# A change to a kernel

A Trainium2 kernel in Tile. Each change is traced through the code before it is run; then its result is given, and at the end why.

## The inputs

From the reference program:

~~~python
D_MODEL = 1024
BATCH = 1
SEQ = 1024
DEPTH = 1
DEC_BATCH = 8
DEC_SEQ = 4
PAST_LEN = 4096
PAGE_SIZE = 128
GROUP_WIDTH = D_MODEL // 2
MIX_WIDTH = 4 * GROUP_WIDTH
CONV_W = 4
GDN_HEADS = 4
GDN_DK = GROUP_WIDTH // GDN_HEADS
GDN_DV = GDN_DK
GDN_CHUNK = 64
SSD_HEADS = 8
SSD_P = GROUP_WIDTH // SSD_HEADS
SSD_GROUPS = 2
SSD_N = 64
SSD_CHUNK = 64
FOX_HEADS = 8
FOX_DH = GROUP_WIDTH // FOX_HEADS
FOX_BLOCK = 128
MEM_LEN = 256
MEM_HEADS = 4
MEM_DH = GROUP_WIDTH // MEM_HEADS
GDN_QKV = 3 * GROUP_WIDTH
SSD_XBC = GROUP_WIDTH + 2 * SSD_GROUPS * SSD_N
FOX_QKV = 3 * GROUP_WIDTH
IN_SPLITS = (GDN_QKV, GDN_HEADS, GDN_HEADS, GROUP_WIDTH,
             SSD_XBC, SSD_HEADS, GROUP_WIDTH,
             FOX_QKV, FOX_HEADS, GROUP_WIDTH,
             GROUP_WIDTH, GROUP_WIDTH)
N_IN = sum(IN_SPLITS)
DEEPNORM_ALPHA = (2 * DEPTH) ** 0.25
DEEPNORM_BETA = (8 * DEPTH) ** -0.25
EPS = 1e-6
NEG_BIG = -1e30
kernel_name = "hymba_gdn_ssd_fox_memory_deepnorm_step"
~~~

The reference program's inputs, by name, type and shape:

~~~text
x_prompt: float32 [1, 1024, 1024]
x_sample: float32 [8, 4, 1024]
state_gdn_conv: float32 [1, 8, 3, 1536]
state_gdn: float32 [1, 8, 4, 128, 128]
state_ssd_conv: float32 [1, 8, 3, 768]
state_ssd: float32 [1, 8, 8, 64, 64]
cache_fox_k: float32 [1, 320, 128, 8, 64]
cache_fox_v: float32 [1, 320, 128, 8, 64]
cache_fox_logf: float32 [1, 320, 128, 8]
cache_mem_k: float32 [1, 8, 256, 4, 128]
cache_mem_v: float32 [1, 8, 256, 4, 128]
page_table: int32 [8, 32]
mem_prompt: float32 [1, 256, 1024]
w_in: float32 [1, 1024, 6424]
gdn_conv_w: float32 [1, 4, 1536]
gdn_conv_b: float32 [1, 1536]
gdn_a_log: float32 [1, 4]
gdn_dt_bias: float32 [1, 4]
gdn_norm_w: float32 [1, 128]
ssd_conv_w: float32 [1, 4, 768]
ssd_conv_b: float32 [1, 768]
ssd_a_log: float32 [1, 8]
ssd_dt_bias: float32 [1, 8]
ssd_d: float32 [1, 8]
ssd_norm_w: float32 [1, 512]
fox_f_bias: float32 [1, 8]
w_mem_kv: float32 [1, 1024, 1024]
w_out: float32 [1, 2048, 1024]
ln_g: float32 [1, 1024]
ln_b: float32 [1, 1024]
~~~

## The kernel

This version passes the check below. Parts that the changes do not touch are left out, as marked.

~~~python
from contextlib import ExitStack, nullcontext
import numpy as np
import concourse.bacc as bacc
import concourse.bass as bass
import concourse.tile as tile
from concourse import mybir
from concourse.bass_utils import run_bass_kernel_spmd
F32 = mybir.dt.float32
F32R = mybir.dt.float32r
BF16 = mybir.dt.bfloat16
I32 = mybir.dt.int32
U32 = mybir.dt.uint32
# ... lines 13 to 15 left out
PSUM = bass.MemoryType.PSUM
DRAM = bass.MemoryType.DRAM
T = 1024
# ... lines 19 to 21 left out
KD = 8
JW = 352
# ... lines 24 to 34 left out
NM, NF = 2, 2
KC = 2
NA, NW = 2, 2
KO = (8, 0)
MARK = (0, 0, 1, 1, 2, 2, 3, 3, 4, 4)
_C = {}
def _const_packs():
# ... lines 42 to 51 left out
    sb = p // 4 == f // 4
# ... lines 53 to 107 left out
def run(gen):
    for _ in gen:
        pass
# ... lines 111 to 133 left out
def _bc(ap, n):
    s = list(ap.shape)
    return ap.unsqueeze(len(s)).to_broadcast(s + [n])
class K:
    def __init__(self, tc, I, O, ctx):
        self.tc, self.nc, self.I, self.O, self.ctx = tc, tc.nc, I, O, ctx
# ... lines 140 to 145 left out
    def c(self, name, rows=128):
        pk, a, b = _C[name]
        return self.C[pk][:rows, a:b]
    def load_const(self, pk, pool, eng=None):
# ... lines 150 to 152 left out
    def pool(self, name, bufs=1, space=None, ctx=None, side=None):
        kw = {"reuse_waits": "tile"} if space is None else {"space": space}
        if side:
            kw["side"] = side
        return (ctx or self.ctx).enter_context(self.tc.tile_pool(name=name, bufs=bufs, **kw))
    def g(self, name):
        pool, tag, bufs = self.bank[_TAG[name]]
        return pool.tile([128, 512], F32, tag=tag, name=name, bufs=bufs)
    def psum(self, name, ctx, side=None, **tags):
        kw = {"side": side} if side else {}
        pool = ctx.enter_context(self.tc.tile_pool(name=name, bufs=1, space=PSUM, reuse_waits="tile", **kw))
        for t, n in tags.items():
            self.bank[t] = (pool, t, n)
    def copy(self, out, in_, eng=None):
        if eng is None:
            eng = "sv"[self.n_evac % 2]
            self.n_evac += 1
        if eng == "s":
            self.nc.scalar.copy(out, in_)
        else:
            self.nc.vector.tensor_copy(out, in_)
    def tr(self, out, in_, n=128):
        self.nc.tensor.transpose(out, in_, self.c("ident", n)[:, :n])
    def setup(self):
        nc, I = self.nc, self.I
        cp = self.cp = self.pool("const")
        dr = self.dr = self.pool("dram", space=DRAM)
        self.bank = {}
# ... lines 181 to 184 left out
        self.pv = cp.tile([128, 95], F32, name="pv")
# ... lines 186 to 203 left out
        self.mixD = [d(f"mixD{g}", 128, 4, T) for g in range(4)]
# ... lines 205 to 208 left out
        nc, I = self.nc, self.I
# ... lines 210 to 217 left out
    def start(self, mem):
# ... lines 219 to 221 left out
        W, rows, P = [], [], [[self.g(f"i{3 * t + j}")[:, :JW] for j in range(3)] for t in range(2)]
# ... lines 223 to 225 left out
        for k in range(KD):
            r = self.row_tile("xr")[:, :TT]
            if k == 0:
                w0 = self.I["w_in"][_TILES["cq0"]]
                wr = self.row_tile("mrow")[:, :KD * 128].rearrange("p (k c) -> p k c", k=KD)
                W.append([self.mx.tile([128, KD, 128], F32R, tag="m" + p, name="m" + p, bufs=NM) for p in "hl"])
# ... lines 232 to 269 left out
        return self.st.tile([128, UW], dtype, tag="row", name=name, bufs=self.nrow)
# ... lines 271 to 281 left out
        (eng or self.se).tensor_tensor(out=l, in0=r, in1=h.bitcast(F32), op=ALU.subtract)
# ... lines 283 to 299 left out
    def projt(self, name, evac, W=None):
# ... lines 301 to 314 left out
    def small(self):
# ... lines 316 to 326 left out
        bias = self.sv[:, 0:20]
# ... lines 328 to 358 left out
        mr = w.tile([128, 20], F32, tag="mr", name="mr", bufs=1)
# ... lines 360 to 366 left out
        gam = self.gam = cp.tile([128, 9, 20], F32, name="gam")
# ... lines 368 to 370 left out
        E = w.tile([128, 8, 8], F32, tag="E", name="E", bufs=1)
# ... lines 372 to 378 left out
        p2 = self.g("cs2")
# ... lines 380 to 415 left out
    def row(self, c, out, eng=None):
        return (eng or self.nc.sync).dma_start(out, self.gS[8 * c:8 * c + 8, :].rearrange("n t -> (n t)").unsqueeze(0).to_broadcast([128, T]))
    def fox_qk(self, which, hp, W=None, done=None):
# ... lines 419 to 460 left out
    def fox(self, hp, ended):
# ... lines 462 to 465 left out
        for h2 in range(2):
            hd = 2 * hp + h2
            a = slice(64 * h2, 64 * h2 + 64)
            q1, k1, k2 = (fx.tile([128, T], F32R, tag=n, name=n, bufs=2) for n in ("q1", "k1", "k2"))
# ... lines 470 to 482 left out
            for m in range(4):
                pair = (2 * m, 2 * m + 1)
                mns, Ss = {}, {}
                for qt in pair:
# ... lines 487 to 489 left out
                    for i, (c0, c1) in enumerate(ch):
                        p = self.g("fs")
                        S = Ss[qt, i] = fx.tile([128, 512], F32, tag="S", name="S", bufs=4)
                        w = c1 - c0
                        w2 = max(w, 256)
                        last = c1 == n
# ... lines 496 to 499 left out
                        nc.vector.tensor_tensor_reduce(out=S[:, :w], in0=p[:, :w], in1=cB[:, c0:c1], op0=ALU.add, op1=ALU.min,
                                                       scale=1.0, scalar=3e38, accum_out=mn[:, i:i + 1])
# ... lines 502 to 509 left out
                for i in range(len(ch)):
                    nb = {qt: min(4, qt + 1 - 4 * i) for qt in pair}
# ... lines 512 to 544 left out
            rr = fx.tile([128, 512], F32, tag="S", name="rr", bufs=4)
# ... lines 546 to 553 left out
    def decode(self):
        nc, I, dp = self.nc, self.I, self.dp
# ... lines 556 to 572 left out
        for gr in range(2):
            ix = dp.tile([128, 32], I32, tag="ix", name="ix", bufs=2)
            nc.scalar.dma_start(ix, I["pt"][4 * gr:4 * gr + 4, :].unsqueeze(1).to_broadcast([4, 32, 32]))
            nc.vector.tensor_scalar(out=ix, in0=ix, scalar1=8.0, scalar2=self.c("hcol"), op0=ALU.mult, op1=ALU.add)
            st = [None, None, None, dp.tile([128, 512], F32, name=f"Oacc{gr}")]
            for j in range(32):
# ... lines 579 to 581 left out
                cb = dp.tile([128, 128], F32, tag="cb", name="cb", bufs=3)
                nc.vector.tensor_tensor_scan(out=cb, data0=lf, data1=self.zcol.to_broadcast([128, 128]),
                                             initial=0.0 if j == 0 else st[2], op0=ALU.add, op1=ALU.add)
                st[2] = cb[:, 127:128]
                kv = [self.page(gr * 4 + b, j) for b in range(4)]
                self.decode_block(QD, gr, st, cb, 128, lambda hp, b: kv[b][:, hp * 128:(hp + 1) * 128], lambda b: kv[b][:, 512:1024])
                yield
            last = dp.tile([128, 1], F32, name=f"last{gr}")
            nc.vector.tensor_copy(last, st[2])
            cb = dp.tile([128, NS], F32, name=f"cnew{gr}")
            nc.vector.scalar_tensor_tensor(out=cb, in0=cn, scalar=last, in1=self.c(f"dnew{gr}"), op0=ALU.add, op1=ALU.add)
            state.append((st, cb))
        for gr in range(2):
            st, cb = state[gr]
            self.decode_block(QD, gr, st, cb, NS, lambda hp, b: self.ks[:, hp, :], lambda b: self.vs)
# ... lines 597 to 600 left out
            nc.vector.scalar_tensor_tensor(out=w.rearrange("p (h d) -> p h d", d=64), in0=w.rearrange("p (h d) -> p h d", d=64),
                                           scalar=r1, in1=_bc(self.c("dmask"), 64), op0=ALU.mult, op1=ALU.mult)
# ... lines 603 to 606 left out
            self.tr(p[:, 0:128], o2.rearrange("p a d -> p (a d)"))
            pv = p[:, 0:128].rearrange("p (b h t) -> p h b t", b=4, h=8)
            for hp in range(4):
                for h2 in range(2):
                    r = slice(64 * h2, 64 * h2 + 64)
                    c = slice(16 * gr, 16 * gr + 16)
                    nc.vector.tensor_tensor(out=self.ms[r, 8 + hp, c].rearrange("p (b t) -> p b t", t=4), in0=pv[r, 2 * hp + h2],
                                            in1=self.gs[r, 8 + hp, c].rearrange("p (b t) -> p b t", t=4), op=ALU.mult)
            yield
    def decode_block(self, QD, gr, st, cb, n, key, value):
# ... lines 617 to 623 left out
        S = dp.tile([128, 128], F32, tag="dS", name="dS", bufs=3)
        mb = dp.tile([128, 4], F32, tag="dmb", name="dmb", bufs=6)
        nc.vector.tensor_tensor_reduce(out=S[:, 0:n], in0=ps[:, 0:n], in1=cb, op0=ALU.add, op1=ALU.min, scale=1.0, scalar=3e38,
                                       accum_out=mb[:, 0:1])
        if m is not None:
            nc.vector.tensor_tensor(out=mb[:, 0:1], in0=mb[:, 0:1], in1=m, op=ALU.min)
            nc.scalar.activation(out=mb[:, 1:2], in_=m, func=AF.Exp, scale=-1.0, bias=mb[:, 0:1])
        nc.scalar.activation(out=S[:, 0:n], in_=S[:, 0:n], func=AF.Exp, scale=-1.0, bias=mb[:, 0:1], accum_out=mb[:, 2:3])
# ... lines 632 to 635 left out
        self.tr(pt[:n, 0:128], S[:, 0:n])
        P = dp.tile([128, 128], F32, tag="dP", name="dP", bufs=3)
        nc.scalar.copy(P[:n], pt[:n, 0:128])
# ... lines 639 to 646 left out
    def page(self, b, j):
        nc = self.nc
        t = self.dp.tile([128, 1024], F32, tag="pg", name="pg", bufs=self.npg)
        after = self.tc.issue_after(self.pages[-4].ins) if len(self.pages) >= 4 else nullcontext()
# ... lines 651 to 654 left out
    def mem(self):
# ... lines 656 to 659 left out
        for a in range(2):
# ... lines 661 to 663 left out
            nc.scalar.copy(h[:, k, :], r)
            nc.vector.tensor_tensor(out=l[:, k, :], in0=r, in1=h[:, k, :].bitcast(F32), op=ALU.subtract)
        W = [self.load_w(self.I["w_mem"][0], mem=True)]
        yield
        for i in range(8):
            if i < 7:
                W.append(self.load_w(self.I["w_mem"][i + 1], mem=True))
            t = mx.tile([128, 256], F32, tag="mt", name="mt", bufs=2)
            yield from self.proj_g(None, lambda j, o, ps: self.copy(t, ps), xh=h, xl=l, width=256, jw=256,
                                   W=W[i])
# ... lines 674 to 676 left out
            else:
                nc.scalar.dma_start(O["mvT"][:, i - 4, :], t)
                p = self.g("mv")
                for m in range(2):
                    self.tr(p[:, m * 128:(m + 1) * 128], t[:, m * 128:(m + 1) * 128])
                t = mx.tile([128, 256], F32, tag="mt", name="mvt", bufs=2)
                self.copy(t, p[:, 0:256])
# ... lines 684 to 695 left out
    def cross(self, h):
# ... lines 697 to 707 left out
        for a in range(2):
            PT = dm.tile([128, 2, 512], F32, tag="PT", name="PT", bufs=2)
            for b2 in range(2):
# ... lines 711 to 716 left out
                P = dm.tile([128, 512], F32, tag="P", name="P", bufs=2)
                for b in range(2):
                    n = 4 * a + 2 * b2 + b
                    s = slice(b * 256, (b + 1) * 256)
                    nc.scalar.activation(out=P[:, s], in_=p[:, s], func=AF.Exp, scale=-1.0, bias=mn[:, b:b + 1], accum_out=rs[:, n:n + 1])
                pT = self.g("cT")
                for m in range(2):
                    for b in range(2):
                        self.tr(pT[:, (2 * m + b) * 128:(2 * m + b + 1) * 128], P[:, b * 256 + m * 128:b * 256 + (m + 1) * 128])
                self.copy(PT[:, :, b2 * 256:(b2 + 1) * 256], pT.rearrange("p (m c) -> p m c", m=2))
# ... lines 727 to 734 left out
        for a in range(2):
            p = self.g("cr")
            for b in range(4):
                n = 4 * a + b
                self.tr(p[:, b * 128:(b + 1) * 128], rs[:, n:n + 1].to_broadcast([128, 128]))
            s = slice(512 * a, 512 * a + 512)
            nc.vector.tensor_tensor(out=g2[:, s], in0=p, in1=g2[:, s], op=ALU.mult)
        nc.scalar.dma_start(self.mixD[3][:, h, :], g2)
    def bexpand(self, pool, src, name, tag, eng, bufs=1):
# ... lines 744 to 746 left out
        for b in range(8):
            eng.tensor_copy(t[:, b, :, 4 * b:4 * b + 4], src[:, :, 4 * b:4 * b + 4])
        return t
    def cross_sample(self):
        nc, dm, I = self.nc, self.dm, self.I
# ... lines 752 to 761 left out
        P = dm.tile([128, 512], F32, tag="P", name="xP", bufs=2)
        nc.vector.tensor_reduce(out=mn, in_=ps[:, 0:256], axis=AX.X, op=ALU.min)
        nc.scalar.activation(out=P[:, 0:256], in_=ps[:, 0:256], func=AF.Exp, scale=-1.0, bias=mn, accum_out=rs)
# ... lines 765 to 767 left out
        for m in range(2):
            self.tr(pT[:, m * 128:(m + 1) * 128], P[:, m * 128:(m + 1) * 128])
# ... lines 770 to 780 left out
        on = dm.tile([128, 128], F32, name="xon")
        nc.vector.tensor_scalar(out=on, in0=o[:, 0:128], scalar1=rs, scalar2=None, op0=ALU.mult)
        p = self.g("zot")
        self.tr(p[:, 0:128], on)
        nc.vector.tensor_tensor(out=self.ms[:, 12:16, :], in0=p[:, 0:128].rearrange("p (h i) -> p h i", h=4), in1=self.gs[:, 12:16, :], op=ALU.mult)
    def conv(self, name, ct, sample, done):
# ... lines 787 to 791 left out
        def ev(j, o, ps):
            m = min(JW, T - o)
            self.copy(u[:, 3 + o:3 + o + m], ps[:, :m], "s")
            if m < JW:
                self.copy(us[:, :, 3:7], ps[:, m:].rearrange("p (b t) -> p b t", t=4), "s")
# ... lines 797 to 801 left out
        nc.scalar.activation(out=y, in_=u[:, 0:CWD], func=AF.Identity, scale=w[:, 0:1], bias=w[:, 4:5])
# ... lines 803 to 812 left out
    def gdn_chunks(self, h, q, k, v):
# ... lines 814 to 820 left out
                nc.tensor.matmul(p[:, c:c + 1], lhsT=j[:, b * 128:(b + 1) * 128], rhs=self.c("one"), start=True, stop=True)
        nc.vector.tensor_copy(self.ssq[:, h, :], p[:, 0:8])
        for n2 in range(4):
# ... lines 824 to 827 left out
            gB, E, ET = two("ggB"), two("gE"), two("gET")
            nc.scalar.dma_start(gB, self.gS[8 * h + 2 * n2:8 * h + 2 * n2 + 2, :].unsqueeze(0).to_broadcast([128, 2, 128]))
            nc.vector.tensor_tensor(out=E, in0=gB, in1=_bc(self.gam[:, c2, h], 128), op=ALU.subtract)
            nc.vector.tensor_scalar(out=ET, in0=E, scalar1=0.0, scalar2=None, op0=ALU.min)
            nc.vector.tensor_scalar(out=E, in0=E, scalar1=0.0, scalar2=None, op0=ALU.max)
            nc.scalar.activation(out=E, in_=E, func=AF.Exp, scale=-1.0)
            nc.scalar.activation(out=ET, in_=ET, func=AF.Exp)
            nc.gpsimd.tensor_tensor(out=E, in0=E, in1=self.c("mstrict").unsqueeze(1).to_broadcast([128, 2, 128]), op=ALU.mult)
            nc.gpsimd.tensor_tensor(out=ET, in0=ET, in1=self.c("mincl").unsqueeze(1).to_broadcast([128, 2, 128]), op=ALU.mult)
            nc.scalar.activation(out=gB, in_=gB, func=AF.Exp)
# ... lines 838 to 840 left out
            for b in range(2):
                s = slice((2 * n2 + b) * 128, (2 * n2 + b + 1) * 128)
                self.tr(p[:, b * 128:(b + 1) * 128], k[:, s])
                self.tr(p[:, 256 + b * 128:256 + (b + 1) * 128], v[:, s])
# ... lines 845 to 857 left out
            nc.vector.tensor_tensor(out=Kp, in0=kv[:, 0], in1=_bc(sc[:, 4, :], 128), op=ALU.mult)
            nc.vector.tensor_tensor(out=Kt, in0=kv[:, 0], in1=_bc(etl, 128), op=ALU.mult)
            for b in range(2):
                nc.scalar.activation(out=Vp[:, b, :], in_=kv[:, 1, b, :], func=AF.Copy, scale=sc[:, 2, b:b + 1])
# ... lines 862 to 864 left out
            for b in range(2):
                s = slice((2 * n2 + b) * 128, (2 * n2 + b + 1) * 128)
                for i, t in enumerate((q, k)):
                    nc.tensor.matmul(p[:, i * 256 + b * 128:i * 256 + (b + 1) * 128], lhsT=k[:, s], rhs=t[:, s], start=True, stop=True)
            for b in range(2):
                nc.vector.scalar_tensor_tensor(out=E[:, b, :], in0=p[:, 256 + b * 128:256 + (b + 1) * 128], scalar=sc[:, 3, b:b + 1],
                                               in1=E[:, b, :], op0=ALU.mult, op1=ALU.mult)
            nc.vector.tensor_tensor(out=ET, in0=p[:, 0:256].rearrange("p (b i) -> p b i", b=2), in1=ET, op=ALU.mult)
            nc.scalar.dma_start(D["A"][:, c2, :], E)
            nc.scalar.dma_start(D["QK"][:, c2, :], ET)
            yield
        L, X, W = (st.tile([64, 16, 16], F32, tag=f"g{n}", name=f"g{n}", bufs=1) for n in "LXW")
# ... lines 877 to 880 left out
        for i in range(1, 16):
            nc.vector.tensor_tensor(out=W[:, 0:i, 0:i], in0=L[:, i:i + 1, 0:i].to_broadcast([64, i, i]),
                                    in1=X[:, 0:i, 0:i].rearrange("p j k -> p k j"), op=ALU.mult)
            nc.vector.tensor_reduce(out=X[:, i, 0:i], in_=W[:, 0:i, 0:i], axis=AX.X, op=ALU.add, negate=True)
        nc.scalar.dma_start(self.dX[h], X)
        yield
    def gdn(self):
        nc, w = self.nc, {}
# ... lines 889 to 895 stand in the diff
        for i in range(8):
            nxt = {}
            solve = self.gdn_solve(i + 1, nxt) if i < 7 else iter(())
            for n, _ in enumerate(self.gdn_scan(i, w)):
                next(solve, None), next(solve, None)
                if n == 1 and i < 7:
                    self.gdn_loads(i + 1)
                yield
            run(solve)
# ... lines 905 to 919 left out
    def big(self, name, src=None, eng=None):
        t = self.ga.tile([128, 4, 128], F32, tag=name, name=name, bufs=NBIG.get(name, 1))
        if src is not None:
            (eng or self.nc.sync).dma_start(t, src)
        return t
    def gdn_solve(self, i, w):
# ... lines 926 to 928 left out
        eng = nc.gpsimd if i == 0 else nc.sync
# ... lines 930 to 935 left out
        A, DT = big("A", D["A"], eng), big("DT")
# ... lines 937 to 940 left out
        for q in Q:
            nc.vector.tensor_tensor(out=AL[q], in0=A[q, :, q], in1=self.c("low")[q].unsqueeze(1).to_broadcast([32, N, 32]), op=ALU.mult)
        p = self.g("lp")
        for n in range(N):
            for i, q in enumerate(Q):
                nc.tensor.matmul(p[q, n * 16:(n + 1) * 16], lhsT=AL[q, n, :], rhs=DT1[q, n, 16:32], start=True, stop=True, tile_position=(32 * i, 32 * i))
        nc.scalar.copy(fl(P1), p[:, 0:N * 16])
        yield
        p = self.g("lt")
        for n in range(N):
            for i, q in enumerate(Q):
                nc.tensor.matmul(p[q, n * 16:(n + 1) * 16], lhsT=D0[q, n, :], rhs=P1[q, n, :], start=True, stop=True, tile_position=(32 * i, 32 * i))
        nc.vector.tensor_tensor(out=DT1[:, :, 16:32], in0=DT1[:, :, 16:32], in1=p[:, 0:N * 16].rearrange("p (n c) -> p n c", n=N), op=ALU.subtract)
# ... lines 954 to 966 left out
        for i in (0, 2):
            nc.scalar.copy(fl(P3[Q[i]]), p[Q[i], 0:N * 32])
# ... lines 969 to 982 left out
        nc.scalar.copy(fl(P2), p[0:64, 0:N * 64])
# ... lines 984 to 989 left out
        Vp, Kp = big("Vp", D["Vp"], eng), big("Kp", D["Kp"], eng)
        w["wv"], w["wk"] = big("wv"), big("wkT")
        for name, e in (("wv", "v"), ("wk", "s")):
# ... lines 993 to 996 left out
            self.copy(fl(w[name]), p, e)
            yield
    def gdn_scan(self, i, w):
# ... lines 1000 to 1004 left out
            self.S = ga.tile([128, 128], F32, tag="S", name="S", bufs=2)
        S, wv, wkT = self.S, w["wv"], w["wk"]
        g2 = g2.rearrange("p n c -> p (n c)")
        so = ga.tile([128, N], F32, tag="so", name="so", bufs=2)
        for n in range(N):
# ... lines 1010 to 1014 left out
            else:
                nc.tensor.matmul(p[:, 0:128], lhsT=wkT[:, n, :], rhs=S, start=True, stop=True)
                nc.vector.tensor_tensor(out=u, in0=wv[:, n, :], in1=p[:, 0:128], op=ALU.subtract)
            po = p[:, 256:384]
            with self.tc.issue_after(nc.tensor.matmul(p[:, 128:256], lhsT=Kt[:, n, :], rhs=u, start=True, stop=True).ins):
# ... lines 1020 to 1033 left out
        nc.vector.tensor_tensor(out=wv, in0=wv, in1=_bc(r, 128), op=ALU.mult)
        p = self.g("sot")
        for n in range(N):
            self.tr(p[:, n * 128:(n + 1) * 128], wv[:, n, :])
        nc.vector.scalar_tensor_tensor(out=g2, in0=p, scalar=self.cw[:, 90:91], in1=g2, op0=ALU.mult, op1=ALU.mult)
        nc.scalar.dma_start(self.mixD[0][:, h, 512 * a:512 * a + 512], g2)
# ... lines 1040 to 1047 left out
    def gdn_sample(self):
# ... lines 1049 to 1053 left out
        for i, s in enumerate((self.beta, self.eg, self.etl, self.gam)):
# ... lines 1055 to 1058 left out
        nc.vector.tensor_tensor(out=t4, in0=p[:, 0:16].rearrange("p (a b) -> p a b", b=4),
                                in1=self.c("hmask").unsqueeze(1).to_broadcast([128, 4, 4]), op=ALU.mult)
# ... lines 1061 to 1063 left out
        for i, s in enumerate((qT, kT, vT)):
            self.tr(p[:, i * 128:(i + 1) * 128], s)
# ... lines 1066 to 1081 left out
        self.tr(p[:, 0:128], rw[:, 3:4].to_broadcast([128, 128]))
        E, ET, qd = sq("xE"), sq("xET"), sq("xqd")
        nc.vector.tensor_scalar(out=E, in0=p[:, 0:128], scalar1=rw[:, 3:4], scalar2=0.0, op0=ALU.subtract, op1=ALU.max)
        nc.vector.tensor_scalar(out=ET, in0=p[:, 0:128], scalar1=rw[:, 3:4], scalar2=0.0, op0=ALU.subtract, op1=ALU.min)
        nc.scalar.activation(out=E, in_=E, func=AF.Exp, scale=-1.0)
        nc.scalar.activation(out=ET, in_=ET, func=AF.Exp)
        nc.scalar.activation(out=j, in_=p[:, 0:128], func=AF.Exp)
        nc.vector.tensor_tensor(out=E, in0=E, in1=self.c("smstrict"), op=ALU.mult)
# ... lines 1090 to 1095 left out
        nc.vector.scalar_tensor_tensor(out=A, in0=p[:, 0:128], scalar=sc[:, 3:4], in1=E, op0=ALU.mult, op1=ALU.mult)
        nc.vector.tensor_tensor(out=QK, in0=p[:, 128:256], in1=ET, op=ALU.mult)
        p = self.g("xat")
        self.tr(p[:, 0:128], A)
        AT, IA, XT = sq("xAT"), sq("xIA"), sq("xXT")
        nc.vector.tensor_copy(AT, p[:, 0:128])
        nc.vector.tensor_tensor(out=IA, in0=self.c("ident"), in1=p[:, 0:128], op=ALU.subtract)
        p = self.g("xa2")
        nc.tensor.matmul(p[:, 0:128], lhsT=AT, rhs=A, start=True, stop=True)
        nc.vector.tensor_tensor(out=AT, in0=self.c("ident"), in1=p[:, 0:128], op=ALU.add)
# ... lines 1106 to 1129 left out
        nc.vector.tensor_tensor(out=u, in0=wv, in1=p[:, 0:128], op=ALU.subtract)
# ... lines 1131 to 1134 left out
        nc.vector.tensor_tensor(out=uM, in0=u.unsqueeze(1).to_broadcast([128, 8, 128]), in1=_bc(self.c("bmask"), 128), op=ALU.mult)
        for h in range(4):
            nc.gpsimd.tensor_tensor(out=St[h], in0=St[h], in1=_bc(self.cdS[:, :, h], 128), op=ALU.mult)
        for h2 in (0, 2):
            for a in range(2):
                P = [self.g("xsu") for _ in range(2)]
# ... lines 1141 to 1152 left out
        on = sq("xon")
        nc.vector.tensor_scalar(out=on, in0=o, scalar1=r, scalar2=None, op0=ALU.mult)
        p = self.g("xot")
        self.tr(p[:, 0:128], on)
        nc.vector.scalar_tensor_tensor(out=self.ms[:, 0:4, :], in0=p[:, 0:128].rearrange("p (h i) -> p h i", h=4), scalar=self.cw[:, 90:91],
                                       in1=self.gs[:, 0:4, :], op0=ALU.mult, op1=ALU.mult)
    def ssd_finish(self, y, gate, rows):
        nc, sb = self.nc, self.sb2
        nc.vector.tensor_tensor(out=y, in0=y, in1=gate, op=ALU.mult)
        j = sb.tile([128, 512], BF16, tag="bj", name="bj", bufs=1)
        so = sb.tile([128, 1], F32, tag="bso", name="bso", bufs=2)
        nc.scalar.activation(out=j[:rows], in_=y, func=AF.Square, accum_out=so[:rows])
        r = sb.tile([128, 1], F32, tag="br", name="br", bufs=2)
        nc.vector.tensor_scalar(out=so[:rows], in0=so[:rows], scalar1=1.0 / 512, scalar2=4 * EPS, op0=ALU.mult, op1=ALU.add)
        nc.gpsimd.tensor_tensor(out=r[:rows], in0=so[:rows], in1=self.c("mhalf", rows)[:, 0:1], op=ALU.pow)
        nc.vector.tensor_scalar(out=y, in0=y, scalar1=r[:rows], scalar2=None, op0=ALU.mult)
    def ssd(self):
        nc, sb = self.nc, self.sb2
        h = sb.tile([128, 4, 64], F32, name="hst")
        nc.gpsimd.memset(h, 0.0)
        cd = sb.tile([128, 8, 4], F32, name="hcd")
# ... lines 1174 to 1182 stand in the diff
            s = slice(n * 128, (n + 1) * 128)
            E = sb.tile([128, 8, 128], F32, tag="bE", name="bE", bufs=2)
            nc.sync.dma_start(E, gam8[n, 4:12, :].unsqueeze(0).to_broadcast([128, 8, 128]))
            bx = sb.tile([128, 6, 128], F32, tag="bx", name="bx", bufs=2)
# ... lines 1187 to 1195 stand in the diff
            xdt = sb.tile([128, 8, 64], F32, tag="xdt", name="xdt", bufs=2)
            xtl = sb.tile([128, 8, 64], F32, tag="xtl", name="xtl", bufs=1)
# ... lines 1198 to 1205 stand in the diff
            nc.vector.tensor_tensor(out=cb, in0=p[:, 128:384].rearrange("p (g i) -> p g i", g=2),
                                    in1=self.c("mincl").unsqueeze(1).to_broadcast([128, 2, 128]), op=ALU.mult)
            if n:
                Cg = sb.tile([128, 4, 128], F32, tag="Cg", name="Cg", bufs=1)
                for g in range(2):
# ... lines 1211 to 1219 stand in the diff
            Y = [self.g("by") for _ in range(2)]
            for k in range(4):
                for g in range(2):
                    q, c = 64 * (k % 2), 128 * (k // 2)
                    nc.tensor.matmul(Y[g][q:q + 64, c:c + 128], lhsT=xdt[:, 4 * g + k, :], rhs=E[:, 4 * g + k, :],
                                     start=(k < 2), stop=(n == 0 and k > 1), tile_position=(0, q))
            if n:
                for k in range(4):
                    for g in range(2):
                        q, c = 64 * (k % 2), 128 * (k // 2)
                        nc.tensor.matmul(Y[g][q:q + 64, c:c + 128], lhsT=h[G[g], k, :], rhs=Cg[G[g], k, :],
                                         start=False, stop=(k > 1), tile_position=(64 * g, q))
            y = sb.tile([128, 4, 128], F32, tag="by", name="by", bufs=2)
            for i in range(4):
                nc.vector.scalar_tensor_tensor(out=y[:, i, :], in0=bx[:, i, :], scalar=self.Dc[:, i:i + 1],
                                               in1=Y[i // 2][:, 128 * (i % 2):128 * (i % 2) + 128], op0=ALU.mult, op1=ALU.add)
            ph = self.g("bh")
            for g in range(2):
                nc.tensor.matmul(ph[G[g], 0:256], lhsT=bt[:, G[g]], rhs=xtl[:, 4 * g:4 * g + 4, :], start=True, stop=True, tile_position=(0, 64 * g))
            if n:
                nc.gpsimd.tensor_tensor(out=h, in0=h, in1=_bc(cd[:, n, :], 64), op=ALU.mult)
            nc.vector.tensor_tensor(out=h, in0=h, in1=ph[:, 0:256].rearrange("p (h c) -> p h c", h=4), op=ALU.add)
            nc.vector.tensor_tensor(out=y, in0=y, in1=gt, op=ALU.mult)
            j = sb.tile([128, 4, 128], F32, tag="bj", name="bj", bufs=1)
            nc.scalar.activation(out=j, in_=y, func=AF.Square)
            j2 = sb.tile([128, 128], F32, tag="bj2", name="bj2", bufs=1)
            nc.vector.tensor_reduce(out=j2, in_=j.rearrange("p i t -> p t i"), axis=AX.X, op=ALU.add)
            p = self.g("bq")
            nc.tensor.matmul(p[:, 0:1], lhsT=j2, rhs=self.c("one"), start=True, stop=True)
# ... lines 1249 to 1255 stand in the diff
    def ssd_sample(self):
        nc, sb = self.nc, self.sb2
        v3 = lambda t: t.rearrange("p (h c) -> p h c", h=8)
        xs = self.bs
        p = self.g("yt")
        for i in range(4):
            self.tr(p[:NS, i * 128:(i + 1) * 128], xs[:, i, :])
        R = slice(0, NS)
        xdt, xD, xtl = (sb.tile([128, 8, 64], F32, tag=t, name="s" + t, bufs=2 if t != "xtl" else 1) for t in ("xdt", "xD", "xtl"))
        nc.vector.tensor_tensor(out=xdt[R], in0=v3(p[:NS]), in1=_bc(self.dt[:NS, 8, :], 64), op=ALU.mult)
        nc.vector.tensor_tensor(out=xD[R], in0=v3(p[:NS]), in1=_bc(self.sv[:NS, 32:40], 64), op=ALU.mult)
        nc.vector.tensor_tensor(out=xtl[R], in0=xdt[R], in1=_bc(self.etl[:NS, 8, 4:12], 64), op=ALU.mult)
        cz = sb.tile([128, 2, NS], F32, name="scz")
        nc.vector.memset(cz, 0.0)
        for g in range(2):
            r = slice(64 * g, 64 * g + 64)
            nc.vector.tensor_copy(cz[r, g, :], xs[r, 5, :])
        CM = sb.tile([128, 8, 2, NS], F32, name="sCM")
# ... lines 1274 to 1279 left out
        self.tr(p[:NS, 0:128], xs[:, 4, :])
        nc.tensor.matmul(p[:NS, 128:192], lhsT=xs[:, 4, :], rhs=cz.rearrange("p g i -> p (g i)"), start=True, stop=True)
        BM = sb.tile([NS, 8, 128], F32, name="sBM")
        nc.vector.tensor_tensor(out=BM, in0=p[:NS, 0:128].unsqueeze(1).to_broadcast([NS, 8, 128]), in1=_bc(self.c("bmask", NS), 128), op=ALU.mult)
        cb = sb.tile([NS, 2, NS], F32, name="scb")
        nc.vector.tensor_tensor(out=cb, in0=p[:NS, 128:192].rearrange("p (g i) -> p g i", g=2),
                                in1=self.c("smincl", NS)[:, 0:NS].unsqueeze(1).to_broadcast([NS, 2, NS]), op=ALU.mult)
        p = self.g("yge")
        for hh in range(8):
            self.tr(p[:NS, hh * NS:(hh + 1) * NS], self.gam[:NS, 8, 4 + hh:5 + hh].to_broadcast([NS, NS]), NS)
        E = sb.tile([NS, 8, NS], F32, name="sE")
        nc.vector.tensor_tensor(out=E, in0=p[:NS, 0:256].rearrange("p (h i) -> p h i", h=8), in1=_bc(self.gam[:NS, 8, 4:12], NS), op=ALU.subtract)
        nc.vector.tensor_scalar(out=E, in0=E, scalar1=0.0, scalar2=None, op0=ALU.min)
        nc.scalar.activation(out=E, in_=E, func=AF.Exp)
        for g in range(2):
            nc.vector.tensor_tensor(out=E[:, 4 * g:4 * g + 4, :], in0=E[:, 4 * g:4 * g + 4, :], in1=cb[:, g:g + 1, :].to_broadcast([NS, 4, NS]), op=ALU.mult)
        py = self.g("yy")
        for hh in range(8):
            nc.tensor.matmul(py[:NS, hh * 64:(hh + 1) * 64], lhsT=E[:, hh, :], rhs=xdt[R, hh, :], start=True, stop=True)
        y = sb.tile([128, 8, 64], F32, tag="by", name="sy", bufs=2)
        nc.vector.tensor_tensor(out=y[R], in0=v3(py[:NS]), in1=xD[R], op=ALU.add)
        cd = sb.tile([128, 8, 4], F32, name="scd")
        for g in range(2):
            r = slice(64 * g, 64 * g + 64)
# ... lines 1304 to 1310 stand in the diff
                                 start=(b2 == 0 and b == 0), stop=(b2 == 3 and b == 1))
            pu = self.g("yu")
            for b in range(2):
                for g in range(2):
                    nc.tensor.matmul(pu[64 * g:64 * g + 64, b * 256:(b + 1) * 256], lhsT=BM[:, 2 * b2 + b, 64 * g:64 * g + 64],
                                     rhs=xtl[R, 4 * g:4 * g + 4, :].rearrange("p h c -> p (h c)"), start=True, stop=True, tile_position=(0, 64 * g))
            hv = hs.rearrange("p b (h c) -> p b h c", h=4)
            for b in range(2):
                nc.vector.tensor_tensor(out=hv[:, b], in0=hv[:, b], in1=_bc(cd[:, 2 * b2 + b, :], 64), op=ALU.mult)
            hf = hs.rearrange("p b c -> p (b c)")
            nc.vector.tensor_tensor(out=hf, in0=hf, in1=pu, op=ALU.add)
            nc.scalar.dma_start(self.O["sss"][:, 2 * b2:2 * b2 + 2, :], hs)
        t = sb.tile([128, 8, 64], F32, tag="xD", name="syt", bufs=2)
        for g in range(2):
            q = slice(4 * g, 4 * g + 4)
            nc.vector.tensor_tensor(out=t[R, q, :], in0=pi[NS * g:NS * g + NS, 0:256].rearrange("p (h c) -> p h c", h=4), in1=_bc(self.eg[:NS, 8, 4 + 4 * g:8 + 4 * g], 64), op=ALU.mult)
        nc.vector.tensor_tensor(out=y[R], in0=y[R], in1=t[R], op=ALU.add)
        yf = y[R].rearrange("p h c -> p (h c)")
        p = self.g("ygs")
        for i in range(4):
            self.tr(p[:NS, i * 128:(i + 1) * 128], self.gs[:, 4 + i, :])
        self.ssd_finish(yf, p[:NS], NS)
        p = self.g("yo")
# ... lines 1334 to 1349 stand in the diff
        nc = self.nc
        if first:
            self.accs = self.ow.tile([128, 1024], F32, name="accs")
        for a in range(2):
            s = slice(512 * a, 512 * a + 512)
            p = self.g("op")
            for k in range(4):
                q = 32 * k
                nc.tensor.matmul(p[q:q + 32, :], lhsT=self.ms[:, k0 + k, :], rhs=W[k][1][:, s], start=True, stop=True, tile_position=(0, q))
            if first:
                nc.scalar.copy(self.accs[:, s], p)
            else:
                nc.vector.tensor_tensor(out=self.accs[:, s], in0=self.accs[:, s], in1=p, op=ALU.add)
    def residual(self, n):
# ... lines 1364 to 1371 stand in the diff
    def out(self, k0, k1, W, first=False, last=False, pre=()):
        nc, I, O, op = self.nc, self.I, self.O, self.op
        g, kn, q0 = k0 // 4, k1 - k0, k0 % 4
        if last:
            lg, lb = (self.op2.tile([128, 1024], F32, name=n) for n in ("lg", "lb"))
            nc.scalar.dma_start(lg, I["lng"].to_broadcast([128, 1024]))
# ... lines 1378 to 1384 stand in the diff
                mh, ml = pre.pop(0) if pre else self.mixed(k0, k1, n)
            if first and n >= NA:
                self.residual(n)
            if last:
                st = op.tile([128, 2, 6], F32, tag="st", name="st", bufs=2)
            for a in range(2):
                s = slice(512 * a, 512 * a + 512)
                p = self.g("op")
                if n < 8:
                    for k in range(kn):
                        for q, (l, w) in enumerate(((mh, 0), (mh, 1), (ml, 0))):
                            nc.tensor.matmul(p[:m], lhsT=l[:, k, :], rhs=W[k][0][:, w, s], start=(k == 0 and q == 0), stop=(k == kn - 1 and q == 2))
# ... lines 1397 to 1402 left out
                if last:
                    nc.vector.bn_stats(out=st[:m, a, :], in_=acc[:, s])
            if last:
# ... lines 1406 to 1412 left out
                if n == 7:
                    for s in S:
                        nc.vector.scalar_tensor_tensor(out=acc[:, s], in0=acc[:, s], scalar=mv[:, 0:1], in1=lg[:, s], op0=ALU.subtract, op1=ALU.mult)
# ... lines 1416 to 1418 left out
                else:
                    nc.vector.scalar_tensor_tensor(out=r[:m, 0:1], in0=mv[:m, 0:1], scalar=-1.0, in1=r[:m, 1:2], op0=ALU.mult, op1=ALU.mult)
                    for s in S:
                        nc.scalar.activation(out=acc[:, s], in_=acc[:, s], func=AF.Identity, scale=r[:m, 1:2], bias=r[:m, 0:1])
# ... lines 1423 to 1426 left out
    def projections(self):
# ... lines 1428 to 1432 left out
        for h in range(4):
            rows = []
            for i, n in enumerate(("aq", "ak", "av")):
# ... lines 1436 to 1442 left out
    def projections_b(self, i0, i1):
        for i in range(i0, i1):
            if self.marks and i > i0:
                self.behind = self.marks[MARK[i - i0]]
            if i < 6:
                yield from self.conv(f"bx{i}", 12 + i, self.bs[:, i, :], lambda t: self.nc.scalar.dma_start(self.bD[i], t))
# ... lines 1449 to 1453 left out
    def run(self):
        nc = self.nc
        self.nrow, self.npg, self.nwo, self.nwr, self.nwh = 7, 10, 4, 1, 2
        R = lambda name, cx: self.pool(name, ctx=cx, side="right")
        cr, cl = ExitStack(), ExitStack()
        with ExitStack() as self.ctx_x:
# ... lines 1460 to 1463 left out
            with ExitStack() as cw, ExitStack() as cp1:
                self.wp = self.pool("w", ctx=cw)
                self.st = self.pool("stage", ctx=cw)
                self.psum("pst", cw, pt=2)
                self.psum("psd", cp1, "right", dA=1, dT=1, dO=2)
                with ExitStack() as cx:
# ... lines 1470 to 1480 left out
                    run(mem)
                with ExitStack() as cd:
                    self.dp = R("dec", cd)
                    self.pt = self.dp.tile([1, 256], I32, name="pt")
                    nc.scalar.dma_start(self.pt, self.I["pt"].rearrange("b j -> (b j)").unsqueeze(0))
# ... lines 1486 to 1492 left out
                    run(proj)
            self.wp = self.pool("w2", ctx=self.ctx_x)
            self.st = self.pool("stage2", ctx=self.ctx_x)
# ... lines 1496 to 1506 left out
            nc.vector.tensor_copy(self.identb, self.c("ident"))
            def foxes():
# ... lines 1509 to 1511 left out
                run(ended)
            fox, gdn = foxes(), self.gdn()
            next(gdn)
            weave((fox, 64), (gdn, 37))
            run(fox), run(gdn)
            run(self.projections_b(NB, 10))
# ... lines 1518 to 1523 stand in the diff
                    run(self.cross(h))
            W = self.out_w(12, 16)
            pre = [self.mixed(12, 16, n) for n in range(2)]
            cr.close()
            self.psum("psr", cl, "right", op=3, s1=3)
            self.op = R("outp", cl)
# ... lines 1530 to 1535 stand in the diff
                    self.dm = self.pool("crsm", ctx=cy)
                    self.cross_sample()
                with ExitStack() as cy:
                    self.ga = self.pool("gdns", ctx=cy)
                    self.load_const("A", self.ga, nc.sync)
                    self.gdn_sample()
                with ExitStack() as cy:
                    self.sb2, sb2 = self.pool("ssds", ctx=cy), self.sb2
# ... lines 1544 to 1560 stand in the diff
    "sgs": (128, 4, 8, 128), "sss": (128, 8, 256),
}
def _layout(inp):
    f = lambda n: np.asarray(inp[n])
    w_in = f("w_in")[0]
    a = {}
# ... lines 1567 to 1593 left out
def kernel(**inputs):
    arrays = _layout(inputs)
    nc = bacc.Bacc("TRN2", target_bir_lowering=False, num_devices=1)
    I = {k: nc.dram_tensor("in_" + k, v.shape, mybir.dt.from_np(v.dtype), kind="ExternalInput").ap() for k, v in arrays.items()}
    O = {k: nc.dram_tensor("out_" + k, s, F32, kind="ExternalOutput").ap() for k, s in _OUTS.items()}
    with tile.TileContext(nc, schedule_with_timeline_sim=True) as tc, ExitStack() as ctx:
        K(tc, I, O, ctx).run()
# ... lines 1601 to 1608 left out
    return tuple(np.ascontiguousarray(t) for t in (
# ... lines 1610 to 1618 left out
~~~

## The check

Each version is built for the chip and then run in the instruction-level simulator with its race detector on. The run must end, and the outputs must be finite and agree with the reference within bounds. A version can fail by a data race, a semaphore race, a deadlock, NaN or inf, wrong values, a read of memory that it has not written, or a refusal by the build. The simulator fills memory that was never written with NaN and refuses most reads of bytes that still belong to an earlier tile. Tile gives a tile its slot at its first write; tiles of one tag take their slots in the order in which the code first writes them, while other ready work may be reordered; a deadlock over slots is found when the kernel is built. The race detector takes semaphore waits and drains, with what follows from them, as order. Queue order serves between TensorE's matmuls and transposes, except in the row-tile case below; on another engine it does not order a compute instruction's write after an earlier compute instruction's read, whatever the distance. It also counts as data races, when nothing orders them, two engines on one PSUM bank and 32-partition quadrant, reads included; two matmuls from different row tiles of one tiling mode into one bank and quadrant; and two Pool instructions in which different Q7 cores both read or both write the same 16 partitions, the cores being counted from each operand's start partition. A wait on an engine's compute instruction covers its earlier compute instructions. Most reads of SBUF or PSUM bytes last written under another tensor's name are refused, padding included.

## Change 1, to the kernel above

~~~diff
--- before.py
+++ after.py
@@ -889,7 +889,7 @@
         self.scan = self.g("su")
         self.D1z = [self.ga.tile([128, 4, 32], F32, name=f"D1z{i}") for i in range(2)]
         for t in self.D1z:
-            nc.vector.memset(t, 0.0)
+            nc.gpsimd.memset(t, 0.0)
         self.gdn_inv(0)
         run(self.gdn_solve(0, w))
         self.gdn_loads(0)
@@ -1174,9 +1174,6 @@
         G = [slice(64 * g, 64 * g + 64) for g in range(2)]
         for g in range(2):
             nc.gpsimd.tensor_copy(cd[G[g]], self.cdP[G[g], :, 4 + 4 * g:8 + 4 * g])
-        Cz = [sb.tile([128, 2, 128], F32, name=f"Cz{i}") for i in range(2)]
-        for c in Cz:
-            nc.gpsimd.memset(c, 0.0)
         gam8 = self.gS.rearrange("(c n) t -> n c t", n=8)
         v3 = lambda t: t.rearrange("p (h c) -> p h c", h=8)
         for n in range(8):
@@ -1187,9 +1184,6 @@
             nc.sync.dma_start(bx, self.bD[:, :, s].rearrange("i p t -> p i t"))
             gt = sb.tile([128, 4, 128], F32, tag="bgl", name="bgl", bufs=2)
             nc.sync.dma_start(gt, self.gbD[:, :, s].rearrange("i p t -> p i t"))
-            cz = Cz[n % 2]
-            for g in range(2):
-                nc.gpsimd.tensor_copy(cz[G[g], g, :], bx[G[g], 5, :])
             p = self.g("bt")
             for i in range(4):
                 self.tr(p[:, i * 128:(i + 1) * 128], bx[:, i, :])
@@ -1198,8 +1192,11 @@
             nc.vector.tensor_tensor(out=xdt, in0=v3(p), in1=_bc(self.dt[:, n, :], 64), op=ALU.mult)
             nc.gpsimd.tensor_tensor(out=xtl, in0=xdt, in1=_bc(self.etl[:, n, 4:12], 64), op=ALU.mult)
             p = self.g("bb")
-            self.tr(p[:, 0:128], bx[:, 4, :])
-            nc.tensor.matmul(p[:, 128:384], lhsT=bx[:, 4, :], rhs=cz, start=True, stop=True)
+            d = nc.tensor.matmul(p[:, 128:256], lhsT=bx[G[0], 4, :], rhs=bx[G[0], 5, :], start=True, stop=True)
+            with self.tc.issue_after(d.ins):
+                d = nc.tensor.transpose(p[:, 0:128], bx[:, 4, :], self.c("ident"))
+            with self.tc.issue_after(d.ins):
+                nc.tensor.matmul(p[:, 256:384], lhsT=bx[G[1], 4, :], rhs=bx[G[1], 5, :], start=True, stop=True)
             bt = sb.tile([128, 128], F32, tag="bt", name="bt", bufs=2)
             nc.scalar.copy(bt, p[:, 0:128])
             cb = sb.tile([128, 2, 128], F32, tag="cb", name="cb", bufs=2)
@@ -1211,9 +1208,8 @@
                     nc.scalar.activation(out=Cg[G[g]], in_=E[G[g], 4 * g:4 * g + 4, :], func=AF.Exp)
                 nc.gpsimd.tensor_tensor(out=Cg, in0=Cg, in1=bx[:, 5:6, :].to_broadcast([128, 4, 128]), op=ALU.mult)
             for hh in range(8):
-                nc.vector.tensor_scalar(out=E[:, hh, :], in0=E[:, hh, :], scalar1=self.gam[:, n, 4 + hh:5 + hh], scalar2=0.0,
-                                        op0=ALU.subtract, op1=ALU.min)
-            nc.scalar.activation(out=E, in_=E, func=AF.Exp)
+                nc.scalar.activation(out=E[:, hh, :], in_=E[:, hh, :], func=AF.Relu, scale=-1.0, bias=self.gam[:, n, 4 + hh:5 + hh])
+            nc.scalar.activation(out=E, in_=E, func=AF.Exp, scale=-1.0)
             for g in range(2):
                 nc.gpsimd.tensor_tensor(out=E[:, 4 * g:4 * g + 4, :], in0=E[:, 4 * g:4 * g + 4, :],
                                         in1=cb[:, g:g + 1, :].to_broadcast([128, 4, 128]), op=ALU.mult)
@@ -1249,7 +1245,6 @@
             r = sb.tile([128, 1], F32, tag="bso", name="bso", bufs=2)
             nc.vector.tensor_scalar(out=r, in0=p[:, 0:1], scalar1=1.0 / 512, scalar2=4 * EPS, op0=ALU.mult, op1=ALU.add)
             nc.gpsimd.tensor_tensor(out=self.rsB[:, n:n + 1], in0=r, in1=self.c("mhalf")[:, 0:1], op=ALU.pow)
-            nc.vector.tensor_tensor(out=y, in0=y, in1=_bc(self.pv[:, 91:95], 128), op=ALU.mult)
             nc.scalar.dma_start(self.mixD[1][:, :, s], y)
             yield
         nc.scalar.dma_start(self.O["pss"].rearrange("g s h c -> (g s) h c"), h)
@@ -1304,7 +1299,7 @@
             nc.vector.tensor_copy(cd[r], self.cdS[r, :, 4 + 4 * g:8 + 4 * g])
         pi = self.g("yi")
         for b2 in range(4):
-            hs = sb.tile([128, 2, 256], F32, tag="shs", name="shs", bufs=2)
+            hs = sb.tile([128, 2, 256], F32, tag="shs", name="shs", bufs=4)
             nc.sync.dma_start(hs, self.I["sst"][:, 2 * b2:2 * b2 + 2, :])
             for b in range(2):
                 nc.tensor.matmul(pi[:2 * NS, 0:256], lhsT=CM[:, 2 * b2 + b].rearrange("p g i -> p (g i)"), rhs=hs[:, b, :],
@@ -1334,16 +1329,21 @@
         for i in range(4):
             self.tr(p[:, i * NS:(i + 1) * NS], yf[:, i * 128:(i + 1) * 128], NS)
         nc.vector.tensor_tensor(out=self.ms[:, 4:8, :], in0=p[:, 0:128].rearrange("p (e i) -> p e i", e=4), in1=_bc(self.pv[:, 91:95], NS), op=ALU.mult)
-    def out_w(self, k0, k1):
+    def out_w(self, k0, k1, pool=None):
         nc, ow = self.nc, self.ow
         W = []
         for k in range(k0, k1):
-            w = ow.tile([128, 2, 1024], F32R, tag="wo", name="wo", bufs=self.nwo)
+            w = (pool or ow).tile([128, 2, 1024], F32R, tag="wo", name="wo", bufs=self.nwo)
             r = ow.tile([128, 1024], F32, tag="wq", name="wq", bufs=4)
             with self.tc.issue_after(self.res[min(NW, len(self.res)) - 1].ins) if self.res else nullcontext():
                 nc.sync.dma_start(r, self.I["w_out"][k])
-            nc.scalar.copy(w[:, 0, :], r)
-            nc.vector.tensor_tensor(out=w[:, 1, :], in0=r, in1=w[:, 0, :].bitcast(F32), op=ALU.subtract)
+            if k0 == 4:
+                f = self.pv[:, 87 + k:88 + k]
+                nc.scalar.activation(out=w[:, 0, :], in_=r, func=AF.Identity, scale=f)
+                nc.vector.scalar_tensor_tensor(out=w[:, 1, :], in0=r, scalar=f, in1=w[:, 0, :].bitcast(F32), op0=ALU.mult, op1=ALU.subtract)
+            else:
+                nc.scalar.copy(w[:, 0, :], r)
+                nc.vector.tensor_tensor(out=w[:, 1, :], in0=r, in1=w[:, 0, :].bitcast(F32), op=ALU.subtract)
             W.append((w, r))
         return W
     def out_s(self, k0, W, first=False):
@@ -1364,8 +1364,9 @@
         self.res.append(self.nc.sync.dma_start(self.acc[:, n, :], self.I["x"][n * 128:(n + 1) * 128, :]))
     def mixed(self, k0, k1, n):
         nc, kn, q0 = self.nc, k1 - k0, k0 % 4
-        raw, mh, ml = (self.ow.tile([128, kn, 128], d, tag=t, name=t, bufs=2) for t, d in (("mr", F32), ("mh", F32R), ("ml", F32R)))
-        nc.sync.dma_start(raw, self.mixD[k0 // 4][:, q0:q0 + kn, n * 128:(n + 1) * 128])
+        pool, nb, eng = self.mixp
+        raw, mh, ml = (pool.tile([128, kn, 128], d, tag=t, name=t, bufs=nb) for t, d in (("mr", F32), ("mh", F32R), ("ml", F32R)))
+        eng.dma_start(raw, self.mixD[k0 // 4][:, q0:q0 + kn, n * 128:(n + 1) * 128])
         nc.scalar.copy(mh, raw)
         nc.gpsimd.tensor_tensor(out=ml, in0=raw, in1=mh.bitcast(F32), op=ALU.subtract)
         return mh, ml
@@ -1378,7 +1379,7 @@
             nc.scalar.dma_start(lb, I["lnb"].to_broadcast([128, 1024]))
             xs = self.op2.tile([NS, 1024], F32, name="xs")
             nc.scalar.dma_start(xs, I["x"][T:TT, :])
-        for n in ((8,) if last else ()) + tuple(range(8)):
+        for n in (0, 8, 1, 2, 3, 4, 5, 6, 7) if last else range(8):
             m = 128 if n < 8 else NS
             acc = self.acc[:, n, :] if n < 8 else xs
             if n < 8:
@@ -1518,6 +1519,7 @@
         with cl:
             self.psum("pss", cl, s2=2)
             self.ow = self.pool("outw", ctx=cl)
+            self.mixp = self.ow, 2, nc.sync
             with ExitStack() as cc:
                 self.dm = self.pool("crs", ctx=cc)
                 for h in range(4):
@@ -1530,6 +1532,7 @@
             self.acc = self.op.tile([128, 8, 1024], F32, name="acc")
             for n in range(NA):
                 self.residual(n)
+            self.mixp = self.op, 3, nc.gpsimd
             with ExitStack() as cx:
                 self.sb2 = R("ssd", cx)
                 with ExitStack() as cy:
@@ -1544,17 +1547,20 @@
                     self.load_const("A", self.sb2, nc.sync)
                     self.ssd_sample()
                     self.sb2 = sb2
+                ow2 = self.pool("outw2", ctx=cl)
                 run(self.ssd())
                 self.out_s(12, W, first=True)
+                V = self.out_w(KO[0], KO[0] + 4, ow2)
                 run(self.out(12, 16, W, first=True, pre=pre))
-                for k in KO:
-                    W = self.out_w(k, k + 4)
-                    self.out_s(k, W)
-                    run(self.out(k, k + 4, W))
+                self.out_s(KO[0], V)
+                W = self.out_w(KO[1], KO[1] + 4)
+                run(self.out(KO[0], KO[0] + 4, V))
+                self.out_s(KO[1], W)
+                V = self.out_w(4, 8, ow2)
+                run(self.out(KO[1], KO[1] + 4, W))
             self.op2 = self.pool("outl", ctx=cl)
-            W = self.out_w(4, 8)
-            self.out_s(4, W)
-            run(self.out(4, 8, W, last=True))
+            self.out_s(4, V)
+            run(self.out(4, 8, V, last=True))
 _OUTS = {
     "yp": (1024, 1024), "ys": (32, 1024), "pco": (128, 18, 3), "sco": (128, 18, 8, 3), "pgs": (128, 4, 128), "pss": (2, 64, 4, 64),
     "kT": (128, 4, TT), "vT": (128, 4, TT), "logf": (128, 9, 8), "mkT": (128, 4, 256), "mvT": (128, 4, 256),
~~~

### Trace

1. The hunks in order.
- H1, `gdn`: the memset of `D1z` moves from VectorE to GpSimd; SBUF tiles [128, 4, 32].
- H2, H3, `ssd`: `Cz`, its memsets and the two GpSimd copies into `cz` are removed.
- H4, `ssd`: the matmul into `p[:, 128:384]` becomes two matmuls of 64 rows into `p[:, 128:256]` and `p[:, 256:384]`, with the transpose into `p[:, 0:128]` between them; one tile `self.g("bb")`, two `issue_after` blocks.
- H5: the clamp of `E` moves to ScalarE as `Relu`, then `Exp` with `scale=-1.0`.
- H6: the multiply of `y` by `pv[:, 91:95]` is removed.
- H7, `ssd_sample`: tag `shs` goes from 2 to 4 slots.
- H8, `out_w`: a `pool` argument for tag `wo`; for `k0 == 4` a scale `pv[:, 87 + k:88 + k]`.
- H9, `mixed`: pool, slot count and DMA engine come from `self.mixp`.
- H10, `out`: order of `n` in the last pass.
- H11, H12: `self.mixp` is set twice.
- H13: new pool `outw2`; weights loaded one group ahead as `V` and `W`.

2. H1. GpSimd writes SBUF only, starting at partition 0, so each Q7 core keeps its own 16 partitions. The two memsets write `D1z0` and `D1z1`, separate tiles. The lines that bind these tiles to their readers are left out; Tile draws the read-after-write wait from the tile's history.

3. H2, H3. No printed line of `ssd` names `cz` after H4; the `cz` of `ssd_sample` is its own tile `scz`. With the copies go the GpSimd waits on the `bx` load and the TensorE wait on GpSimd. The new matmuls read `bx` directly and take their own wait on `nc.sync.dma_start(bx, ...)`.

4. H4, values. Before, `cz[G[g], g, :]` held `bx[G[g], 5, :]` and zeros elsewhere, so output block g was the sum over the 64 partitions of group g. Now block 0 contracts `bx[0:64, 4, :]` with `bx[0:64, 5, :]` into columns 128:256, and block 1 contracts partitions 64:128 into columns 256:384. `cb` reads `p[:, 128:384]` as `(g i)` with g=2, the same layout. Each matmul has `start=True, stop=True`; the Trainium skill, page "PSUM — Partial Sum Buffer", states that a first matmul clears the written-bits of its bank and not the data, so the three results stand side by side. Columns 0:384 are all written before `bt` and `cb` read them.

5. H4, banks and row tiles. `g` returns `pool.tile([128, 512], F32, ...)`: 2 KiB a partition, one bank. Trip n=0 issues on TensorE:
- M0: K=64 from partition 0, M=128, bytes 512 to 1023, all four quadrants.
- T: transpose with K=128, bytes 0 to 511, all four quadrants.
- M1: K=64 from partition 64, M=128, bytes 1024 to 1535, all four quadrants.
The Trainium skill, page "TensorE: Matmul & The Clock Gate", states that the row of the tile position follows the start partition of the operands. M0 therefore runs in row tile 0 and M1 in row tile 64, both of size 64 by 128, one tiling mode. Trips n=3 and n=7 repeat this in whichever bank the tag gives.

6. H4, what orders M1 after M0? The first `issue_after(d.ins)` puts T behind M0, the second puts M1 behind T; both are NoSync edges, queue order with no semaphore. M1 waits on the `bx` DMA and on release of the bank by earlier readers, neither of which follows from M0 completing. No other engine reads `p` between M0 and M1: `nc.scalar.copy(bt, ...)` and the `cb` multiply come after all three. Does T bridge the pair? M0 to T and T to M1 are pairs of different modes, where queue order serves. But the check takes only waits and drains, with what follows from them, as order, and says queue order does not serve across row tiles; the pair M0, M1 is such a pair in one bank and quadrant. The PSUM page also says software must synchronise different row tiles in one bank. The loop `Y = [self.g("by") for _ in range(2)]` gives each row tile `(64 * g, q)` its own bank; H4 does not. Nothing printed closes this. One doubt stays: the change of tiling mode at T might count as a drain, and the Trainium skill does not say.

7. H5. Relu(gam − E) is max(gam − E, 0), and Exp of its negative is exp(min(E − gam, 0)), the old value. The bias is a [128, 1] SBUF pointer, legal for ScalarE. `Cg` reads `E` on ScalarE just before the in-place `Relu`; this write after read on one engine needs a wait, which Tile derives from the tile `E`.

8. H6 with H8. For k=4..7, `87 + k` gives columns 91..94, the removed `pv[:, 91:95]`. Partition p of `y[:, i, :]` is the contraction row p of `w_out[4 + i]`, so the factor moves from the left operand to the weight rows. The sum of squares for `rsB` was taken before the removed line and is unchanged. The low part is r·f − hi. `out_s` uses `W[k][1]`, the raw `r`, and `ms[:, 4:8, :]` keeps its `pv` multiply, so the sample path is scaled once. The lines of `out` for n=8 are left out.

9. H13, slots. Tag `wq` has 4 slots in `ow`. Group 12 holds all four until `out_s(12, W)` has read them; that call precedes `out_w(8, 12, ow2)`. Likewise `out_s(8, V)` precedes `out_w(0, 4)`, and `out_s(0, W)` precedes `out_w(4, 8, ow2)`. Tag `wo` in `ow`: group 0 waits for `out(12, 16)`, which needs nothing from group 0. Tag `wo` in `ow2`: group 4 waits for `out(8, 12, V)`, traced earlier. In each chain the reader is traced ahead of the writer, so no slot cycle forms.

10. H9, H11, H12. `pre` uses two slots per tag in `ow`, as before. Later calls use `op` with 3 slots and a GpSimd DMA from F32 to F32, no cast. Each tile is consumed in its own trip of `out`.

11. Space. `outw2` adds 4 × 8 KiB = 32 KiB; `op` adds 3 tags × 3 × 2 KiB = 18 KiB; `shs` adds 4 KiB in `ssds`; `Cz` returns 2 KiB. `outw2` opens after `ssds` is left. The total cannot be formed, since the constants and `out` tiles are left out.

12. H10. n=0 pops `pre` or calls `mixed`; n=8 reads `xs` and `accs`, both written earlier in the trace. Each n below 8 has its own `acc` slice; n=8 works on `xs`.

13. Weighing. Values, slots and new operands close. A refusal for space would come first, at build, but the printed lines do not establish it. The pair M0, M1 of step 6 is present on every schedule from trip n=0 of `ssd`, held apart by queue order alone. The forecast is a data race in the `bb` bank, with the mode change at the transpose as the one way out.

Verdict before the run: it fails with a data race (chance of passing: 36 in 100).

### Result

The version failed with a data race.

~~~text
PsumBankConflict: PSUM bank conflict (core 0): PE WRITE(bb_16345) and the earlier PE WRITE(bb_16345) both use PSUM bank 4, partitions 0-31, and nothing orders them: the earlier instruction is PE instruction #6921 and engine PE is only synchronized with PE instructions through #6915. PSUM collision: two Tensor Engine matmuls from different row tiles (stationary operands at SBUF partitions 0 and 64, tiling mode 64x128) write the same PSUM bank quadrant (partitions 0-127 and 0-127) without ordering. The PE array runs different row tiles of one tiling mode concurrently; on trn2 this is NRT error 1004 (PSUM_COLLISION) at 4 or more fp32 columns per matmul and silently wrong sums at 1-2 columns.
Prior Instruction I-16346 :  PE Matmult out=[dt.float32@bb_16345_set+128:[[512, 128], [1, 128]]] in=[dt.float32@bx_16332_set+640:[[768, 64], [1, 128]], dt.float32@bx_16332_set+512:[[768, 64], [1, 128]]] start_tensor_calc=True stop_tensor_calc=True tile_size=(64, 128) tile_position=(0, 0) 
Current Instruction I-16348 :  PE Matmult out=[dt.float32@bb_16345_set+256:[[512, 128], [1, 128]]] in=[dt.float32@bx_16332_set+49792:[[768, 64], [1, 128]], dt.float32@bx_16332_set+49664:[[768, 64], [1, 128]]] start_tensor_calc=True stop_tensor_calc=True tile_size=(64, 128) tile_position=(64, 0)  update:S[PE_49]+=3
~~~

## Trying a fix

Step 6 found it: instructions I-16346 and I-16348 are its M0 and M1, in PSUM bank 4. Synchronization reaches only #6915, while M0 is #6921. Tracing M1 after ScalarE's bt copy supplies a wait covering M0 and keeps one bank; no second printed place repeats the slip.

~~~diff
--- before.py
+++ after.py
@@ -1196,8 +1196,8 @@
             with self.tc.issue_after(d.ins):
                 d = nc.tensor.transpose(p[:, 0:128], bx[:, 4, :], self.c("ident"))
+            bt = sb.tile([128, 128], F32, tag="bt", name="bt", bufs=2)
+            nc.scalar.copy(bt, p[:, 0:128])
             with self.tc.issue_after(d.ins):
                 nc.tensor.matmul(p[:, 256:384], lhsT=bx[G[1], 4, :], rhs=bx[G[1], 5, :], start=True, stop=True)
-            bt = sb.tile([128, 128], F32, tag="bt", name="bt", bufs=2)
-            nc.scalar.copy(bt, p[:, 0:128])
             cb = sb.tile([128, 2, 128], F32, tag="cb", name="cb", bufs=2)
             nc.vector.tensor_tensor(out=cb, in0=p[:, 128:384].rearrange("p (g i) -> p g i", g=2),
~~~

The copy waits for the transpose, which is queued behind M0. Tile then makes M1 wait for the copy because both touch one bank, so M1 follows M0 by semaphores. No slot or byte is added, and the copied columns stay intact when M1 clears written-bits. The risk is a later fault that the early stop hid, or a schedule shifted by the new wait; both seem smaller than the case for passing. Chance of passing: 84 in 100.

The patched version passed the check.

The run confirms that the wait orders M1 behind M0; the patched version was not run on a chip. It cures the fault: the wait on the `bt` copy covers the transpose and M0 before it, and both matmuls keep one bank. It gives up issuing M1 straight after the transpose: M1 now stands behind ScalarE's read. No other printed place needs mending, and no run tested the other hunks alone.

## Why change 1 failed

The rule is in the message and in the Trainium skill, page "PSUM — Partial Sum Buffer": different row tiles of one tiling mode must not write one bank and quadrant without synchronisation, and disjoint columns do not help. In the passing kernel one 128-row matmul against the zero-padded `cz` wrote both blocks, so no second row tile existed. On a chip, overlapping writes of 128 columns raise error 1004; whether the transpose keeps these two from overlapping was not run.

The trace in hindsight. Steps 5 and 6 decided it and hold: row tiles 0 and 64, one mode, one bank, NoSync edges only. The message settles step 6's doubt for the check: the transpose counted as no order. The version was built, so step 11's space doubt and step 9's slot chains close. The patched version passes with the other hunks kept, which in the simulator supports steps 2, 7, 8, 10 and 12. Steps 2, 8, 11 and 12 rested on left-out lines; step 12 did not say so for the n=8 path, nor step 8 for where `rsB` is applied. Step 3 overstates one point: from n=1 on, the GpSimd multiply into `Cg` still reads `bx`, so GpSimd still has to wait for that load; the forecast did not rest on this.

To carry over. When one 128-row matmul is split into matmuls whose operands start at different partitions, check that row tiles of one tiling mode write different PSUM banks or different 32-partition quadrants, or that a semaphore wait or a drain orders the two. The same holds for any matmuls in different row tiles, split or not. `issue_after` and a TensorE matmul or transpose placed between them are queue order, which the check does not accept across row tiles of one tiling mode in one bank and quadrant.
